# A change to a kernel

A Trainium2 kernel in raw Bass. Each change is traced through the code before it is run; then its result is given, and at the end why.

## The inputs

From the reference program:

~~~python
D_MODEL = 1024
BATCH = 1
SEQ = 512
DEPTH = 1
MIX_WIDTH = D_MODEL
SSM_WIDTH = MIX_WIDTH // 2
SSM_GROUP = 16
SSM_GROUPS = SSM_WIDTH // SSM_GROUP
SSM_STATE = 64
ATTN_WIDTH = MIX_WIDTH - SSM_WIDTH
HEAD_DIM = 64
N_Q_HEADS = ATTN_WIDTH // HEAD_DIM
N_KV_HEADS = 2
Q_PER_KV = N_Q_HEADS // N_KV_HEADS
KV_WIDTH = N_KV_HEADS * HEAD_DIM
IN_WIDTH = SSM_WIDTH + ATTN_WIDTH + 2 * KV_WIDTH
WINDOW = 128
BLOCK = 128
ROPE_DIM = HEAD_DIM // 4
ROPE_THETA = 500000.0
D_FF = -(-8 * D_MODEL // (3 * 256)) * 256
NORM_EPS = 1e-6
DT_MIN = 1e-3
DT_MAX = 1e-1
MASK_VALUE = -1e30
DEPTH_2 = 2
N_MIXERS = 2
N_ATTN_LAYERS = (DEPTH_2 + 1) // 2
N_HGRN_LAYERS = DEPTH_2 // 2
ATTN_HEAD_DIM = 64
ATTN_HEADS = D_MODEL // ATTN_HEAD_DIM
DILATED_PATTERNS = ((128, 1), (512, 4), (2048, 16))
N_GROUPS = len(DILATED_PATTERNS)
ROPE_THETA_2 = 10000.0
HGRN_EXPAND = 128
HGRN_HEADS = D_MODEL // HGRN_EXPAND
HGRN_DK = HGRN_EXPAND
HGRN_DV = D_MODEL // HGRN_HEADS
HGRN_CHUNK = 64
def setup_inputs(seed=0):
    out = dict(first_inputs(seed))
    for name, value in second_inputs(seed + 1).items():
        if name != "x":
            out[name + "_2"] = value
    return out
def setup_inputs(seed=0):
    import zlib
    import numpy as np
    out = dict(_drawn_inputs(seed))
    spreads = {}
    factors = {'ssm_lambda_re': 200.0,
     'b_glu': 5.164,
     'attn_sinks': 7.005,
     'hgrn_norm_g_2': 67.866,
     'lb_logits_2': 8.0,
     'ssm_lambda_im': 35.104,
     'ssm_log_dt': 40.856,
     'ssm_b_re': 48.376,
     'ssm_b_im': 48.768,
     'ssm_c_re': 48.768,
     'ssm_c_im': 48.928}
    for name, (base, spread) in spreads.items():
        noise = np.random.default_rng([zlib.crc32(name.encode()), seed]).standard_normal(out[name].shape)
        drawn = base * np.exp(spread * noise) if base else spread * noise
        out[name] = __import__('jax').numpy.asarray(drawn.astype(out[name].dtype))
    for name, factor in factors.items():
        out[name] = (out[name] * factor).astype(out[name].dtype)
    return out
~~~

## The kernel

This version passes the check below. Parts that the changes do not touch are left out, as marked.

~~~python
from contextlib import ExitStack
import numpy as np
import concourse.bass as bass
from concourse import mybir
P = 128
T = 512
D = 1024
DC = D // P
TB = T // P
CLASSES = 4
assert CLASSES == TB
HALF = 512
N_PAIR = 16
GW = 32
STEP = 4
CHUNKS = T // STEP
# ... lines 17 to 25 left out
SLAB = 2048
# ... lines 27 to 43 left out
        self.before = before
# ... lines 45 to 49 left out
def plan():
    rows = [("w_in", 5, 8, [2] * 5), ("w_glu", 4, 4, [2, 2]), ("w_out", 4, 8, [2, 2])]
# ... lines 52 to 70 left out
GAIN_AT = dict(zip(GAINS, np.cumsum([0] + GAIN_COLS[:-1]).tolist()))
N_GAIN = sum(GAIN_COLS)
def build(nc, w, x_in, gains_in, lam_in, sink_in, bc_in, c_in, pos_in, iota_in, const_in, freq_in, mask_in, rope2_in,
# ... lines 74 to 78 left out
    KB = 1024
# ... lines 80 to 82 left out
    XH_AT = WL_AT + 16 * KB
    XL_AT = XH_AT + 16 * KB
    H_AT = XL_AT + 16 * KB
    Y_AT = H_AT + 16 * KB
    BIG_AT = Y_AT + 16 * KB
    EX_AT = BIG_AT + 64 * KB
    used = [EX_AT]
    def at(name, offset, shape, dt=f32):
        return nc.alloc_sbuf_tensor_at(name, [P] + list(shape), dt, offset=offset)
    where = {}
    def extra(name, shape, dt=f32):
        size = int(np.prod(shape)) * (2 if dt == bf16 else 4)
        where[name] = used[0]
        used[0] += (size + 31) // 32 * 32
        return at(name, where[name], shape, dt)
# ... lines 98 to 104 left out
    hid_hi = at("hid_hi", BIG_AT, [16, T], f32r)
    hid_lo = at("hid_lo", BIG_AT + 32 * KB, [16, T], f32r)
    x_raw = at("x_raw", Y_AT, [DC, T])
    u = at("u", Y_AT, [4, STEP, CHUNKS])
    q1 = at("q1", Y_AT + 8 * KB, [4, T])
    o1_tok = at("o1_tok", BIG_AT + 16 * KB, [TB, HALF])
    mask_raw = at("mask_raw", H_AT, [6 * P])
    bc = at("bc", H_AT + 12 * KB, [4, N_PAIR, 16])
    ab_re = at("ab_re", BIG_AT, [STEP, N_PAIR, GW])
    ab_neg = at("ab_neg", BIG_AT + 8 * KB, [STEP, N_PAIR, GW])
    ca_re = at("ca_re", BIG_AT + 16 * KB, [STEP, N_PAIR, GW])
    ca_im = at("ca_im", BIG_AT + 24 * KB, [STEP, N_PAIR, GW])
    lw = at("lw", BIG_AT + 32 * KB, [2, STEP, 4, P])
    ang_low = at("ang_low", BIG_AT + 32 * KB, [N_PAIR, CHUNKS])
    ab_part = at("ab_part", BIG_AT + 32 * KB, [4, STEP, N_PAIR, 16])
    cos_c = at("cos_c", BIG_AT + 48 * KB, [N_PAIR, CHUNKS])
    sin_c = at("sin_c", BIG_AT + 56 * KB, [N_PAIR, CHUNKS])
    sq1 = at("sq1", XH_AT + 8 * KB, [4, T])
    s_re = at("s_re", XH_AT, [N_PAIR, CHUNKS])
    v_re = at("v_re", XH_AT + 8 * KB, [N_PAIR, CHUNKS])
    s_im = at("s_im", XL_AT, [N_PAIR, CHUNKS])
    v_im = at("v_im", XL_AT + 8 * KB, [N_PAIR, CHUNKS])
    k_tau = at("k_tau", H_AT, [4, STEP, P])
    k1 = at("k1", H_AT + 8 * KB, [T])
    v1 = at("v1", H_AT + 10 * KB, [T])
    v1_tok = at("v1_tok", H_AT + 12 * KB, [TB, P])
    rot1 = at("rot1", BIG_AT, [2, T])
    p1 = at("p1", BIG_AT + 4 * KB, [4, 4 * P])
    p1_t = at("p1_t", BIG_AT + 12 * KB, [2, 4 * P])
    qkv = at("qkv", BIG_AT, [2, PAIR_TILES, T])
    v_tok = at("v_tok", BIG_AT + 36 * KB, [2, GROUPS, TB, P])
    p2 = at("p2", BIG_AT + 48 * KB, [2, 4 * P])
    p2_t = at("p2_t", BIG_AT + 52 * KB, [2, 4 * P])
    o_near = at("o_near", BIG_AT + 56 * KB, [2, TB, 64])
    o_class = at("o_class", BIG_AT + 58 * KB, [2, 2, CLASSES, 66])
    o2_tok = at("o2_tok", Y_AT, [TB, D])
    hg_q = at("hg_q", BIG_AT, [2, T])
    hg_s = at("hg_s", BIG_AT + 4 * KB, [2, T])
    hg_k = at("hg_k", BIG_AT + 8 * KB, [2, T])
    hg_v = at("hg_v", BIG_AT + 12 * KB, [2, T])
    f_cum = at("f_cum", BIG_AT + 16 * KB, [2, T])
    q_dec = at("q_dec", BIG_AT + 20 * KB, [2, T])
    k_dec = at("k_dec", BIG_AT + 24 * KB, [2, T])
    hg_o = at("hg_o", BIG_AT + 32 * KB, [HG_HEADS, T])
    xo_lo = at("xo_lo", BIG_AT + 32 * KB, [HG_HEADS, T], f32r)
    xo_hi = at("xo_hi", BIG_AT + 48 * KB, [HG_HEADS, T], f32r)
# ... lines 151 to 155 left out
    ident, swap1, ones = (consts[:, n, :] for n in range(3))
# ... lines 157 to 162 left out
    lam = extra("lam", [3, N_PAIR])
    par = extra("par", [28, N_PAIR])
    power = extra("power", [2, STEP + 1, N_PAIR])
    gin = extra("gin", [2, STEP, N_PAIR])
    iota = extra("iota", [CHUNKS])
# ... lines 168 to 171 left out
    root = extra("root", [T])
    rstd = extra("rstd", [T])
    by_token = extra("by_token", [4, TB])
    tmp = extra("tmp", [4, T])
    c_re = extra("c_re", [N_PAIR, GW])
    c_im = extra("c_im", [N_PAIR, GW])
    assert used[0] <= nc.sbuf_usable_end, used[0] - nc.sbuf_usable_end
    ca_part = [at("ca_part0", where["sq"], [STEP, N_PAIR, 16]), at("ca_part1", where["tmp"] + 4 * KB, [STEP, N_PAIR, 16]),
# ... lines 180 to 185 stand in the diff
    run_mask = at("run_mask", where["rope_c"], [T])
    stat = at("stat", where["c_im"], [4, 16])
    half_glu = at("half_glu", where["c_im"] + 256, [4])[:, :]
    near_max = at("near_max", where["c_im"] + 512, [2, 2, TB])
    near_sum = at("near_sum", where["c_im"] + 576, [2, 2, TB])
    mix = at("mix", where["c_im"] + 640, [5, 2 * TB])
    o_far = at("o_far", where["root"], [2, TB, 66])
    rope_cc = at("rope_cc", where["sq"], [T])
    rope_sc = at("rope_sc", where["sq"] + 2 * KB, [T])
    lbp = at("lbp", where["c_im"] + 256, [6, HG_HEADS])
    start_mask = at("start_mask", where["rope_s"], [T])
    state = at("state", where["tmp"] + 2 * KB, [8, P])
    acc, acc_sq = tmp[:, 0, :], tmp[:, 1, :]
    m1, m2, m_class = masks[:, 0:256], masks[:, 256:512], masks[:, 512:768]
    def gain(name, c):
        return gains[:, GAIN_AT[name] + c:GAIN_AT[name] + c + 1]
    def to_classes(bank):
        return bank.rearrange("p (u r) -> p r u", r=CLASSES)
    def by_phase(bank):
        return bank.rearrange("p (c l) -> p l c", l=STEP)
    def in_classes(tile):
        return tile.rearrange("p (r u) -> p r u", r=CLASSES)
    def chunk(buf, c):
        if isinstance(c, int):
            return buf[:, c, :]
        return buf[:, ds(c, 1), :].rearrange("p a t -> p (a t)")
    ps = nc.alloc_psum_tensor("ps", [P, 8, T], f32)
    SUM, MEAN, ROW = 7, 6, 6
    O_LAST = 4
    SPREAD_MEAN = 4
    SPREAD = {"pre_mix": SUM, "ssm": 3, "post_mix": 5, "pre_ffn": 4, "post_ffn": 5,
# ... lines 217 to 219 left out
    def counts(rows):
        at_, n = {}, 0
        for name, c in rows:
            at_[name] = n
            n += c
        return at_
    XB = counts([("w_in", 8), ("w_glu", 4), ("w_out", 8), ("gate_up", 8), ("attn_in", 8), ("attn_out", 8),
# ... lines 227 to 244 left out
    PR = {name: k for k, name in enumerate(
        ["lr", "dt", "z", "k", "f", "e", "two_k", "em1", "mag", "th", "r", "r_turn", "r_hi", "r_lo", "sin", "sin_half",
         "c1", "am1", "ai", "den", "nr", "ni", "fr", "fi", "t0", "t1", "mag2", "mag4"])}
    def sem(name):
        return nc.alloc_semaphore(name)
# ... lines 250 to 256 left out
    xlo_ready = sem("xlo_ready")
# ... lines 258 to 279 left out
    consts_ready = sem("consts_ready")
# ... lines 281 to 285 left out
    sines_ready = sem("sines_ready")
    rope_ang = sem("rope_ang")
    rope_ready = sem("rope_ready")
    pads_zero = sem("pads_zero")
    ab_ready, ca_ready = sem("ab_ready"), sem("ca_ready")
    lw_done, lw_ready = sem("lw_done"), sem("lw_ready")
    kt_done, kt_ready, kt_zero = sem("kt_done"), sem("kt_ready"), sem("kt_zero")
    angle_ready, table_ready = sem("angle_ready"), sem("table_ready")
# ... lines 294 to 299 stand in the diff
    vt1_done, vt1_ready = sem("vt1_done"), sem("vt1_ready")
    kr1_swap, kr1_ready = sem("kr1_swap"), sem("kr1_ready")
    qr1_swap, qr1_ready = sem("qr1_swap"), sem("qr1_ready")
    s1_done = sem("s1_done")
    max1_ready = sem("max1_ready")
    p1_ready = sem("p1_ready")
    p1t_done, p1t_ready = sem("p1t_done"), sem("p1t_ready")
    o1_done, o1_ready = sem("o1_done"), sem("o1_ready")
# ... lines 308 to 363 left out
    def next_width(st, c):
        own = c < len(st.body) - 1 or st.trips > 1
        after = [s for s in STAGES.values() if s.before is st] if c == len(st.body) - 1 else []
# ... lines 367 to 377 left out
    def run(eng, st, body):
        if st.trips == 1:
            body(0, False)
        elif st is LAST:
# ... lines 382 to 387 left out
    with nc.Block() as block:
# ... lines 389 to 418 left out
            for c in range(DC):
                sp.wait_ge(result_ready, c + 1)
                sp.dma_start(out[:, c, :], h[:, c, :]).then_inc(out_done, 16)
            sp.wait_ge(out_done, 16 * DC)
        @block.gpsimd
        def _(pool):
            for pads in (ab_re, ab_neg, ca_re, ca_im):
                last = pool.memset(pads[:, :, :, :], 0.0)
# ... lines 427 to 432 stand in the diff
                    last = pool.tensor_tensor(acc_sq if c else acc, y[:, c, :], y[:, c, :], ALU.mult)
                    if c:
                        pool.drain()
                        last = pool.tensor_tensor(acc, acc, acc_sq, ALU.add)
                    if c < DC - 2:
                        pool.drain()
                last.then_inc(acc_ready, 1)
            def send(pa, old):
# ... lines 441 to 443 left out
                pool.sem_inc(sums_sent, 1)
# ... lines 445 to 454 left out
        def _(pe):
# ... lines 456 to 474 left out
            def bank_read(st, t):
                before = st.before
                if before is None:
# ... lines 478 to 529 left out
            def out_chunk(st, xs, c, k):
                slot = (st.slab0 + c) % 2
                pe.wait_ge(xlo_ready, XB[st.name] + k + 1)
# ... lines 533 to 544 left out
            def dense(name, operand=None, xs=None, hid=None, beside=None, begun=0):
                st = STAGES[name]
                if name in PAIRED:
                    read_out(st.before, st)
                    first_pair(st, xlo_ready, XB[operand], beside)
# ... lines 550 to 553 left out
                if operand or hid is not None:
                    first_slab(st, xs, hid_ready if hid is not None else xlo_ready,
                               hid if hid is not None else XB[operand], None, range(begun, st.kc))
# ... lines 557 to 566 left out
            def sum_chunk(name, n, c):
# ... lines 568 to 571 left out
                token_sum(SUM, sq[:, j % 2, :], c == 0, c == n - 1).then_inc(sq_used, 1)
# ... lines 573 to 577 left out
            def spread(bank, column):
                for b in range(TB):
                    last = pe.transpose(ps[:, bank, b * P:(b + 1) * P], column[:, b:b + 1].to_broadcast([P, P]), ident)
# ... lines 581 to 584 left out
            def row_sum(name, k):
# ... lines 586 to 588 left out
                pe.matmul(ps[:, SUM, :], ones, sq[:, (SB[name] + k) % 2, :], start=k == 0, stop=k == DC - 1).then_inc(sq_used, 1)
            def turn_row(nth):
                pe.wait_ge(row_ready, nth)
                for b in range(TB):
                    last = pe.matmul(ps[:, ROW, b:b + 1], root[0:1, b * P:(b + 1) * P], one[0:1, :], start=b == 0, stop=True,
                                     skip_group_check=True)
                last.then_inc(row_turned, 1)
            def acc_sum(name):
                pe.wait_ge(root_ready, SK[name])
                pe.wait_ge(acc_ready, ACC[name] + 1)
                token_sum(SUM, acc, True, False)
                pe.wait_ge(sq_ready, SB[name] + 1)
                token_sum(SUM, sq[:, SB[name] % 2, :], False, True).then_inc(sq_used, 1)
                spread_rstd(name)
            def turn_input(part):
                j, n = divmod(part, 2)
                if part == 0:
                    pe.wait_ge(ab_ready, 1)
                if j:
                    pe.wait_ge(lw_ready, 2 * j + n - 1)
                ab = (ab_re, ab_neg)[n]
                for i in range(4):
                    last = pe.transpose(ps[:, 2 + n, i * P:(i + 1) * P],
# ... lines 612 to 624 stand in the diff
                pe.wait_ge(wlo_ready, st.slab0 + c + 1)
                for m in range(2):
                    t = 2 * c + m
                    if t >= len(W_IN_BANKS):
                        pe.wait_ge(tile_free["dve"], t + 1 - len(W_IN_BANKS))
                    o = ps[:, W_IN_BANKS[t % len(W_IN_BANKS)], :]
                    for k in range(st.kc):
                        a, nth = (m * st.kc + k) * P, m * st.kc + k
                        if c == 1 and nth == 3:
                            spread_rstd("pre_mix")
                        if c == 4 and TURN_FROM <= nth < TURN_FROM + 2 * STEP:
# ... lines 636 to 640 left out
            pe.wait_ge(consts_ready, 16)
            st = STAGES["w_in"]
            first_slab(st, None, xlo_ready, XB["w_in"], lambda k: sum_chunk("pre_mix", DC, k))
            for c in range(1, 5):
                w_in_slab(c)
            def ssm_in(bt):
                if bt:
                    pe.wait_ge(bu_free, bt)
                for ii in range(2):
                    i = 2 * bt + ii
                    for n in range(2):
                        for l in range(STEP):
                            for q in range(4):
                                rows, at_ = slice(GW * q, GW * q + GW), 2 * P * n + P * ii
                                last = pe.matmul(ps[:, 2 + q, at_:at_ + P], lw[rows, n, l, i, :], u[rows, i, l, :],
                                                 start=l == 0, stop=l == STEP - 1)
                last.then_inc(bu_done, 1)
            def ssm_direct(i):
                if i >= 2:
                    pe.wait_ge(pre_gelu, i - 1)
                for tau in range(STEP):
                    pe.matmul(ps[:, (6, SUM)[i % 2], P * tau:T], k_tau[:, i, tau, :],
                              u[:, i, 0:STEP - tau, :].rearrange("p l c -> p (l c)"), start=tau == 0, stop=False,
                              skip_group_check=True)
            def ssm_out(i):
                for l in range(STEP):
                    for ca, v in ((ca_re, v_re), (ca_im, v_im)):
                        for q in range(4):
                            last = pe.matmul(ps[GW * q:GW * q + GW, (6, SUM)[i % 2], P * l + 1:P * l + P],
                                             ca[:, l, 4 * i + q, :], v[:, 4 * i + q, 0:CHUNKS - 1], start=False,
                                             stop=l == STEP - 1 and ca is ca_im, skip_group_check=True)
                last.then_inc(yssm_done, 1)
            def turn_tokens1():
# ... lines 674 to 677 left out
                for b in range(TB):
                    last = pe.transpose(ps[:, 0, b * P:(b + 1) * P], v1[:, b * P:(b + 1) * P], ident)
                last.then_inc(vt1_done, 1)
            pe.wait_ge(lw_ready, 2 * STEP)
            pe.wait_ge(tile_free["dve"], STAGES["w_in"].tiles - 2)
            ssm_in(0)
            direct_weights()
            pe.wait_ge(kt_ready, 1)
            pe.wait_ge(root_ready, SK["pre_mix"] + 1)
            ssm_direct(0)
            ssm_direct(1)
            ssm_in(1)
# ... lines 690 to 695 stand in the diff
                    ssm_out(2 * bt + ii)
                if bt == 0:
                    turn_tokens1()
            pe.wait_ge(mask_ready, 1)
            pe.wait_ge(vt1_ready, 1)
            pe.wait_ge(kr1_ready, 1)
            glu_st = STAGES["w_glu"]
# ... lines 703 to 712 left out
            def turn1(s):
                i, hh, b, n = STEPS1[s]
                pe.wait_ge(p1_ready, s + 1)
                if s == 0:
                    pe.wait_ge(pre_gelu, 4)
                if s >= 2:
                    pe.wait_ge(p1t_ready, s - 1)
                for m in range(2):
                    for j in range(n):
                        last = pe.transpose(ps[:, (5, SUM)[s % 2], (m * n + j) * P:(m * n + j + 1) * P],
                                            p1[:, s % 4, (2 * m + j) * P:(2 * m + j + 1) * P], ident)
                last.then_inc(p1t_done, 1)
            def glu_part(s):
                for unit in range(GLU_FROM[s], GLU_FROM[s + 1]):
                    t, k = divmod(unit, glu_st.kc)
                    slot = (glu_st.slab0 + t // 2) % 2
                    if unit == 0:
                        pe.wait_ge(xlo_ready, XB["w_glu"] + glu_st.kc)
# ... lines 731 to 748 left out
            def values1(s):
# ... lines 750 to 753 left out
                for m in range(2):
                    for j in range(n):
                        last = pe.matmul(ps[:, 6, 64 * m:64 * m + 64], p1_t[:, s % 2, (m * n + j) * P:(m * n + j + 1) * P],
                                         v1_tok[:, b + 1 - n + j, 64 * hh:64 * hh + 64], start=j == 0, stop=j == n - 1)
# ... lines 758 to 772 left out
            first_slab(STAGES["w_out"], None, xlo_ready, XB["w_out"], chunks=range(2))
            pe.wait_ge(o1_scaled, TB)
            for c in range(4):
                for b in range(TB):
                    last = pe.transpose(ps[:, 4 + c, b * P:(b + 1) * P], o1_tok[:, b, c * P:(c + 1) * P], ident)
# ... lines 778 to 795 left out
            def scores2(pa, old, b):
# ... lines 797 to 799 left out
                for hh in range(2):
                    rows = slice(64 * hh, 64 * hh + 64)
                    pe.matmul(ps[:, 2 + hh, 0:near * P], qkv[rows, old, 0, b * P:(b + 1) * P],
                              qkv[rows, old, 1, (b + 1 - near) * P:(b + 1) * P], start=True, stop=True)
                for g in range(1, GROUPS):
                    for hh in range(2):
                        rows = slice(64 * hh, 64 * hh + 64)
                        last = pe.matmul(ps[:, 2 + hh, (1 + g) * P:(2 + g) * P], qkv[rows, old, 3 * g, b * P:(b + 1) * P],
# ... lines 808 to 868 left out
            def turn_output(c, bank):
                if c == 0:
                    pe.wait_ge(vtok_ready, 3 * HEAD_PAIRS)
                elif c < DC - 1:
                    pe.wait_ge(xlo_ready, XB["attn_out"] + c)
# ... lines 874 to 902 left out
            def dense_normed(name, part, layer, xs=None, hid=None, operand=None, begun=0):
# ... lines 904 to 911 left out
                for t in range(4 if paired else st.body[0], DC):
# ... lines 913 to 923 left out
                    for k in range(st.kc):
                        if (t, k) == shift_point:
                            pe.wait_ge(root_ready, SK[mean])
                            pe.wait_ge(y_ready, out + 1)
                            pe.matmul(ps[:, SUM, :], ones, y[:, 0, :], start=True, stop=True).then_inc(acc_summed, 1)
# ... lines 929 to 943 left out
                token_sum(SUM, sq[:, j % 2, :], False, True).then_inc(sq_used, 1)
# ... lines 945 to 1031 left out
            def first_triple():
                pe.wait_ge(whi_ready, st.slab0 + 1)
                for c, k in TRIPLE_ORDER:
                    slot, js = (st.slab0 + c) % 2, (0, 1) if c == 0 else (2,)
                    if c == 0:
                        pe.wait_ge(xhi_ready, XB["hgrn_in"] + k + 1)
# ... lines 1038 to 1049 left out
                    if c == 0:
                        pe.wait_ge(xlo_ready, XB["hgrn_in"] + k + 1)
# ... lines 1052 to 1071 left out
        def _(act):
            small = [(lam, lam_in), (sink, sink_in), (freq, freq_in),
                     (pos, pos_in), (iota, iota_in), (bc, bc_in), (c_re, c_in[:, 0]), (c_im, c_in[:, 1]),
# ... lines 1075 to 1077 left out
            act.dma_start(consts[:, :, :], const_in).then_inc(consts_ready, 16)
# ... lines 1079 to 1081 left out
            def split_hi(st, c, i, unready=False):
# ... lines 1083 to 1088 left out
                act.activation(w_hi[:, slot, 0:width], raw[:, slot, 0:width], ACT.Copy).then_inc(whi_ready, 1)
            def part_hi(event, c, src, scale=1.0):
                act.activation(chunk(x_hi, c), src, ACT.Copy, scale=scale).then_inc(xhi_ready, 1)
# ... lines 1092 to 1096 left out
            def take_root(name, n, width, e=0):
# ... lines 1098 to 1101 left out
                act.activation(root4, ps[:, SUM, 0:TB], ACT.Sqrt, bias=eps[:, e:e + 1], scale=1.0 / width) \
                   .then_inc(root_ready, 1)
            act.wait_ge(raw_ready[0], 16)
            act.activation(w_hi[:, 0, :], raw[:, 0, :], ACT.Copy).then_inc(whi_ready, 1)
            act.wait_ge(gains_ready, 16)
            for c in range(DC):
                if c % 4 == 0:
                    act.wait_ge(x_ready[c // 4], 16)
                part_hi("w_in", c, x_raw[:, c, :], gain("g_pre_mix", c))
# ... lines 1111 to 1118 left out
            act.activation(par[:, PR["sin"], :], par[:, PR["r"], :], ACT.Sin)
            act.activation(par[:, PR["sin_half"], :], par[:, PR["r"], :], ACT.Sin, scale=0.5).then_inc(sines_ready, 1)
            def sin_cos(co, si, angle, unit):
                act.activation(co, angle, ACT.Abs, scale=unit)
                act.activation(si, angle, ACT.Sin, scale=unit)
                act.drain()
# ... lines 1125 to 1127 left out
            act.activation(masks[:, :], mask_raw[:, :], ACT.Copy)
            act.activation(ident_b[:, :], ident, ACT.Copy).then_inc(mask_ready, 1)
            split_hi(w_in, 2, 0)
            act.wait_ge(angle_ready, 1)
            sin_cos(cos_c[:, :, :], sin_c[:, :, :], sin_c[:, :, :], 2 * PI_IN).then_inc(table_ready, 1)
            split_hi(w_in, 3, 0)
            split_hi(w_in, 4, 0)
            for j in range(STEP):
                for n, sign in enumerate((1.0, -1.0)):
                    act.wait_ge(lw_done, 2 * j + n + 1)
                    act.activation(lw[:, n, STEP - 1 - j, :, :].rearrange("p a c -> p (a c)"), ps[:, 2 + n, :],
                                   ACT.Copy, scale=sign).then_inc(lw_ready, 1)
            act.wait_ge(kt_zero, 1)
            act.wait_ge(kt_done, 1)
            for q in range(4):
                rows = slice(GW * q, GW * q + GW)
# ... lines 1144 to 1156 stand in the diff
            def gate(c, i):
                act.wait_ge(tile_done, st.tile0 + 2 * c + 2 + 4 * i)
                act.wait_ge(tile_free["dve"], st.free0 + 2 * c - 2 + 4 * i)
                act.wait_ge(gains_ready, 16)
                act.activation(tmp[:, c, :], ps[:, GLU_BANKS[2 * c + 1], :], ACT.Tanh, bias=half_glu[:, 2 * i + c:2 * i + c + 1],
                               scale=0.5)
                act.drain()
                act.activation(tmp[:, c, :], tmp[:, c, :], ACT.Copy, bias=0.5, scale=0.5).then_inc(gate_ready, 1)
# ... lines 1165 to 1167 left out
            act.activation(half_glu, gains[:, GAIN_AT["b_glu"] + 4:GAIN_AT["b_glu"] + 8], ACT.Copy, scale=0.5)
            act.drain()
# ... lines 1170 to 1185 left out
            def row_square(b):
                act.wait_ge(o1_ready, 13 + b)
                act.drain()
# ... lines 1189 to 1197 left out
            act.drain()
# ... lines 1199 to 1205 left out
            for c in range(4):
                act.wait_ge(o1t_done, c + 1)
                part_hi("w_out", 4 + c, ps[:, 4 + c, :], gain("g_attn", c))
# ... lines 1209 to 1230 left out
            for c in range(DC):
                act.wait_ge(y_ready, YB["res_mix"] + c + 1)
                part_hi("gate_up", c, h[:, c, :], gain("g_pre_ffn", c))
                square("pre_ffn", c, h[:, c, :])
            act.wait_ge(sq_used, SB["pre_ffn"] + DC)
            act.activation(root[0:1, :], ps[0:1, SUM, :], ACT.Copy).then_inc(row_ready, 1)
# ... lines 1237 to 1239 left out
            for n in range(2):
                def gated(st, c, i, n=n):
# ... lines 1242 to 1247 left out
                    act.activation(chunk(hid_hi, k), tmp[:, 3, :], ACT.Copy).then_inc(hid_half, 1)
# ... lines 1249 to 1260 left out
            def attention(p, sub, i, project, attend):
                old, pa = 1 - sub, p - 1
                for j in range(10):
                    if first(p) and j == 0:
                        split_hi(st, 1, 0)
                    if project and j <= 8 and j % 2 == 0 and not (first(p) and j <= 2):
# ... lines 1267 to 1270 left out
                        act.activation(w_hi[:, n0 % 2, :], raw[:, n0 % 2, :], ACT.Copy).then_inc(whi_ready, 1)
# ... lines 1272 to 1293 left out
                    if project and j <= 8:
# ... lines 1295 to 1299 left out
                        if j % 3 != 2:
# ... lines 1301 to 1304 left out
                            for a in range(4):
                                to, at_ = 32 * a, 32 * (a ^ 1)
# ... lines 1307 to 1314 left out
            def value_out(p, sub, t):
                act.wait_ge(vt2_done, 3 * p + t // 3 + 1)
                act.activation(v_tok[:, sub, t // 3, :, :].rearrange("p a c -> p (a c)"), ps[:, 7, :],
                               ACT.Copy).then_inc(vtok_ready, 1)
# ... lines 1319 to 1332 left out
            def hidden(key):
                def body(st, c, i):
                    for m in range(2):
# ... lines 1336 to 1340 left out
                        act.drain()
                        act.activation(chunk(hid_hi, k), tmp[:, t % 2, :], ACT.Square).then_inc(hid_half, 1)
                return body
            def flat_trips(st, body):
                paired = st.name in OUT_PAIRED
                if paired:
# ... lines 1347 to 1349 left out
                    for half, done in enumerate((half_hi, whi_ready)):
                        cols = slice(SLAB // 2 * half, SLAB // 2 * half + SLAB // 2)
                        act.activation(w_hi[:, slot, cols], raw[:, slot, cols], ACT.Copy).then_inc(done, 1)
# ... lines 1353 to 1359 left out
            def normed_out(name, layer, part):
# ... lines 1361 to 1363 left out
                def body(c, i):
                    for m in range(st.body[c]):
                        t = st.cum[c] + m + st.cum[-1] * i
                        if t == shift:
                            act.wait_ge(acc_summed, nth + 1)
                            act.activation(root[:, :], ps[:, SUM, :], ACT.Copy, scale=1.0 / P).then_inc(root_ready, 1)
# ... lines 1370 to 1397 left out
            def split_next(hd, par, i, n):
# ... lines 1399 to 1403 left out
                act.activation(w_hi[:, slot, 0:width], raw[:, slot, 0:width], ACT.Copy).then_inc(whi_ready, 1)
# ... lines 1405 to 1412 left out
            def step(hd, par, i, project, attend):
# ... lines 1414 to 1434 left out
                if attend:
                    act.wait_ge(oh_done, a + 1)
                    act.activation(sq[:, 0, :], ps[:, SUM if project else O_LAST, :], ACT.Square).then_inc(sq_ready, 1)
                if project:
                    act.wait_ge(tile_done, st.tile0 + 3 * hd + 3)
                    act.activation(hg_v[:, par, :], banks[2], ACT.Copy).then_inc(tile_free["act"], 1)
# ... lines 1441 to 1445 left out
            def head_hi(hd):
                act.wait_ge(oh_ready, hd + 1)
                act.activation(chunk(xo_hi, hd), chunk(hg_o, hd), ACT.Copy).then_inc(xhi_ready, 1)
# ... lines 1449 to 1459 left out
        def _(dve):
            tt, ts, stt, settle = dve.tensor_tensor, dve.tensor_scalar, dve.scalar_tensor_tensor, dve.drain
# ... lines 1462 to 1468 left out
            def second_lo(name, half):
                n0 = STAGES[name].slab0 + 1
                slot = n0 % 2
                cols = slice(SLAB // 2 * half, SLAB // 2 * half + SLAB // 2)
# ... lines 1473 to 1476 left out
            def next_lo(st, half):
                slot, cols = st.slab0 % 2, slice(SLAB // 2 * half, SLAB // 2 * half + SLAB // 2)
# ... lines 1479 to 1482 left out
            def part_lo(event, c, src):
                dve.wait_ge(xhi_ready, XB[event] + c + 1)
                tt(chunk(x_lo, c), src, chunk(x_hi, c).bitcast(f32), ALU.subtract).then_inc(xlo_ready, 1)
            def part_lo_gain(event, c, src, scale):
                dve.wait_ge(xhi_ready, XB[event] + c + 1)
                stt(x_lo[:, c, :], src, scale, x_hi[:, c, :].bitcast(f32), ALU.mult, ALU.subtract).then_inc(xlo_ready, 1)
# ... lines 1489 to 1500 left out
            tt(w_lo[:, 0, :], raw[:, 0, :], w_hi[:, 0, :].bitcast(f32), ALU.subtract).then_inc(wlo_ready, 1)
# ... lines 1502 to 1541 left out
            stt(col("em1"), col("two_k"), -1.0, col("t0"), ALU.add, ALU.add)
            ts(col("k"), col("th"), float(1 / TWO_PI), ROUND, ALU.mult, ALU.add)
            settle()
            ts(col("mag"), col("em1"), 1.0, None, ALU.add)
            ts(col("k"), col("k"), ROUND, None, ALU.subtract)
# ... lines 1547 to 1549 left out
            ts(col("r"), col("r"), PI_IN, -PI_IN, ALU.min, ALU.max)
            settle()
            ts(col("r_turn"), col("r"), float(1 / TWO_PI), None, ALU.mult).then_inc(turn_ready, 1)
            settle()
            ts(col("t1"), col("r_turn"), 65536.0, ROUND, ALU.mult, ALU.add)
            dve.tensor_copy(col("r_lo"), col("r"))
            settle()
            ts(col("r_hi"), col("t1"), ROUND, 1 / 65536.0, ALU.subtract, ALU.mult)
            settle()
            reduce_turns(col("r_lo"), col("r_hi"), 0)
            ts(col("r_lo"), col("r_lo"), float(1 / TWO_PI), None, ALU.mult).then_inc(turn_ready, 1)
            dve.tensor_copy(tmp[:, 1, :], pos[:, :])
            settle()
            ts(tmp[:, 1, :], tmp[:, 1, :], freq[:, 0:1], None, ALU.mult)
            settle()
            ts(tmp[:, 0, :], tmp[:, 1, :], float(1 / TWO_PI), ROUND, ALU.mult, ALU.add)
            settle()
            ts(tmp[:, 0, :], tmp[:, 0, :], ROUND, None, ALU.subtract)
            settle()
            reduce_turns(tmp[:, 1, :], tmp[:, 0, :], 0)
            ts(tmp[:, 1, :], tmp[:, 1, :], PI_IN, -PI_IN, ALU.min, ALU.max).then_inc(rope_ang, 1)
            def input_powers():
                dve.wait_ge(sines_ready, 1)
                tt(col("c1"), col("sin_half"), col("sin_half"), ALU.mult)
                tt(col("ai"), col("mag"), col("sin"), ALU.mult)
                settle()
                stt(col("c1"), col("c1"), -2.0, col("mag"), ALU.mult, ALU.mult)
# ... lines 1577 to 1590 left out
                tt(col("ni"), col("ni"), col("t0"), ALU.subtract)
# ... lines 1592 to 1598 left out
                ts(power[:, 0, 1, :], col("am1"), 1.0, None, ALU.add)
# ... lines 1600 to 1606 left out
                tt(power[:, 0, 2, :], col("t0"), col("t1"), ALU.subtract)
                ts(power[:, 1, 2, :], col("den"), 2.0, None, ALU.mult)
# ... lines 1609 to 1611 left out
                product(gin[:, 0, :, :], gin[:, 1, :, :], (power[:, 0, 0:STEP, :], power[:, 1, 0:STEP, :]),
                        col("fr"), col("fi"), STEP)
            def product(out_re, out_im, many, one_re, one_im, n):
                parts = [tmp[:, 2, 64 * k:64 * k + n * N_PAIR].rearrange("p (j a) -> p j a", j=n) for k in range(4)]
                one_re, one_im = (one.unsqueeze(1).to_broadcast([P, n, N_PAIR]) for one in (one_re, one_im))
# ... lines 1617 to 1621 left out
                tt(out_re, parts[0], parts[1], ALU.subtract)
                tt(out_im, parts[2], parts[3], ALU.add)
                settle()
            def by_power(table):
                return table.unsqueeze(3).to_broadcast([P, STEP, N_PAIR, 16])
            def each_power(n):
                return bc[:, n, :, :].unsqueeze(1).to_broadcast([P, STEP, N_PAIR, 16])
            def input_matrix():
# ... lines 1630 to 1634 left out
                for g in range(2):
                    rows, cols = slice(64 * g, 64 * g + 64), slice(16 * g, 16 * g + 16)
                    tt(ab_re[rows, :, :, cols], ab_part[rows, 0], ab_part[rows, 1], ALU.subtract)
                    last = stt(ab_neg[rows, :, :, cols], ab_part[rows, 2], -1.0, ab_part[rows, 3], ALU.mult, ALU.subtract)
                settle()
                dve.sem_inc(ab_ready, 1)
            def output_matrix():
                p_re, p_im = by_power(power[:, 0, 1:STEP + 1]), by_power(power[:, 1, 1:STEP + 1])
                dve.wait_ge(rope_ready, 1)
                tt(ca_part[0][:, :, :, :], p_re, each_power(0), ALU.mult)
                tt(ca_part[1][:, :, :, :], p_im, each_power(1), ALU.mult)
                tt(ca_part[2][:, :, :, :], p_im, each_power(0), ALU.mult)
                settle()
                for g in range(2):
                    rows, cols = slice(64 * g, 64 * g + 64), slice(16 * g, 16 * g + 16)
                    tt(ca_re[rows, :, :, cols], ca_part[0][rows], ca_part[1][rows], ALU.subtract)
                settle()
                tt(ca_part[0][:, :, :, :], p_re, each_power(1), ALU.mult)
# ... lines 1653 to 1659 stand in the diff
            r_hi, r_lo, r_turn = (col(n).unsqueeze(2).to_broadcast([P, N_PAIR, CHUNKS]) for n in ("r_hi", "r_lo", "r_turn"))
            ang, turns, low = sin_c[:, :, :], cos_c[:, :, :], ang_low[:, :, :]
            def angles_begin():
                tt(turns, steps, r_turn, ALU.mult)
                tt(ang, steps, r_hi, ALU.mult)
                settle()
                ts(turns, turns, ROUND, None, ALU.add)
                tt(low, steps, r_lo, ALU.mult)
                settle()
            def angles_end():
                stt(turns, turns, ROUND, ang, ALU.subtract, ALU.subtract)
                settle()
                tt(ang, low, turns, ALU.subtract)
                settle()
                ts(ang, ang, 0.5, -0.5, ALU.min, ALU.max).then_inc(angle_ready, 1)
# ... lines 1675 to 1677 left out
            def take(t):
                dve.wait_ge(tile_done, t + 1)
                bank = ps[:, W_IN_BANKS[t % len(W_IN_BANKS)], :]
                if t < 4:
                    tt(u[:, t, :, :], by_phase(bank), by_phase(rstd[:, :]), ALU.mult).then_inc(tile_free["dve"], 1)
# ... lines 1683 to 1694 left out
            input_powers()
            take(4)
            take(5)
            split_lo(st, 3, 0)
            input_matrix()
            take(6)
            take(7)
            split_lo(st, 4, 0)
# ... lines 1703 to 1716 stand in the diff
                some = slice(8 * bt, 8 * bt + 8)
                re, im = (ps[:, 2:6, 2 * P * n:2 * P * n + 2 * P].rearrange("p q (s c) -> p q s c", s=2) for n in range(2))
                cos, sin, out_re, out_im, more_re, more_im = (
                    buf.rearrange("p (s q) c -> p q s c", s=2) for buf in
                    (cos_c[:, some, :], sin_c[:, some, :], v_re[:, some, :], v_im[:, some, :], part_re[:, :, :], part_im[:, :, :]))
                dve.wait_ge(table_ready, 1)
                dve.wait_ge(bu_done, bt + 1)
                tt(out_re, re, cos, ALU.mult)
                tt(more_re, im, sin, ALU.mult)
                tt(out_im, im, cos, ALU.mult)
                tt(more_im, re, sin, ALU.mult).then_inc(bu_free, 1)
                settle()
                tt(out_re, out_re, more_re, ALU.add)
                tt(out_im, out_im, more_im, ALU.subtract)
                settle()
                for pr in range(8 * bt, 8 * bt + 8):
                    mag = par[:, PR["mag4"], pr:pr + 1].to_broadcast([P, CHUNKS])
# ... lines 1734 to 1739 stand in the diff
                    flat(buf[:, some, :]) for buf in (cos_c, sin_c, s_re, s_im, v_re, v_im))
# ... lines 1741 to 1753 stand in the diff
            demodulate(1)
            def rotate1(tile, bank, n):
                tt(rot1[:, n % 2, :], ps[:, bank, :], rope_s[:, :], ALU.mult)
                tt(tile, tile, rope_c[:, :], ALU.mult)
                settle()
                return tt(tile, tile, rot1[:, n % 2, :], ALU.add)
# ... lines 1760 to 1776 stand in the diff
                at_ = GAIN_AT["b_glu"] + 2 * i + c
                stt(y[:, 2 * i + c, :], ps[:, GLU_BANKS[2 * c], :], gains[:, at_:at_ + 1], tmp[:, c, :], ALU.add,
                    ALU.mult).then_inc(tile_free["dve"], 2)
                settle()
                dve.sem_inc(y_ready, 1)
            def maximum1(s):
                i, hh, b, n = STEPS1[s]
# ... lines 1784 to 1789 left out
                stt(st_[:, 2:4], st_[:, 0:2], 0.125, sinks, ALU.mult, ALU.max)
                settle()
                ts(st_[:, 4:6], st_[:, 2:4], -1.0, None, ALU.mult)
                tt(st_[:, 6:8], sinks, st_[:, 2:4], ALU.subtract).then_inc(max1_ready, 1)
            def scale1(s):
# ... lines 1795 to 1801 left out
                for m in range(2):
                    at_ = 256 * i + 128 * m + 64 * hh
                    last = ts(o1_tok[:, b, at_:at_ + 64], ps[:, 6, 64 * m:64 * m + 64], st_[:, 12 + m:13 + m], None, ALU.mult)
# ... lines 1805 to 1807 left out
            part_lo("w_glu", 3, tmp[:, 3, :])
            rotate_q1(2)
            for s in range(16):
# ... lines 1811 to 1814 left out
                dve.tensor_copy(p1_t[:, s % 2, 0:2 * n * P], ps[:, (5, SUM)[s % 2], 0:2 * n * P]).then_inc(p1t_ready, 1)
# ... lines 1816 to 1827 left out
            def merge(c):
                stt(y[:, c, :], y[:, c, :], gain("g_ssm", c), scale, ALU.mult, ALU.mult).then_inc(merge_ready, 1)
# ... lines 1830 to 1836 left out
            for b in range(TB):
                ts(o1_tok[:, b, :], o1_tok[:, b, :], rstd4[:, b:b + 1], None, ALU.mult).then_inc(o1_scaled, 1)
# ... lines 1839 to 1843 left out
            for c in range(4):
                part_lo_gain("w_out", 4 + c, ps[:, 4 + c, :], gain("g_attn", c))
# ... lines 1846 to 1868 left out
            def keep(t, bank):
                ts(chunk(y, t), bank, 1.0, None, ALU.mult).then_inc(tile_free["dve"], 1)
            def keep_and_tell(t, bank):
                ts(chunk(y, t), bank, 1.0, None, ALU.mult).then_inc(tile_free["dve"], 1)
                settle()
                dve.sem_inc(y_ready, 1)
            def add_and_tell(t, bank):
                tt(chunk(y, t), bank, chunk(y, t), ALU.add).then_inc(tile_free["dve"], 1)
                settle()
                dve.sem_inc(y_ready, 1)
            def residual(t, bank):
                stt(chunk(y, t), chunk(h, t), ALPHA, bank, ALU.mult, ALU.add).then_inc(tile_free["dve"], 1)
            def residual_and_tell(t, bank):
                residual(t, bank)
                settle()
                dve.sem_inc(y_ready, 1)
            def post_norm(name, g, after):
                scale = invert(name)
                for c in range(DC):
                    stt(y[:, c, :], y[:, c, :], gain(g, c), scale, ALU.mult, ALU.mult)
# ... lines 1889 to 1907 left out
            for n in range(2):
                def gated(st, c, i, n=n):
                    k = c + 2 * i
                    for m in range(2):
# ... lines 1912 to 1917 left out
                        if m == 0:
                            dve.sem_inc(gate_scaled, 1)
# ... lines 1920 to 1923 left out
                    tt(chunk(hid_lo, k), tmp[:, 3, :], chunk(hid_hi, k).bitcast(f32), ALU.subtract).then_inc(hid_ready, 1)
# ... lines 1925 to 1928 left out
            def join(pair, sub):
                def flat(buf):
                    return buf.rearrange("p h b -> p (h b)")
# ... lines 1932 to 1942 left out
                tt(mixed, lows, far_max, ALU.subtract).then_inc(mix_half, 1)
# ... lines 1944 to 1963 left out
            def attention(p, sub, i, project, attend):
                old, pa = 1 - sub, p - 1
                for j in range(10):
# ... lines 1967 to 1972 left out
                    if attend and j in (1, 3, 5, 7):
# ... lines 1974 to 1977 left out
                        dve.sem_inc(s2_seen, 1)
# ... lines 1979 to 1985 left out
                        ts(o_class[:, old, :, b, 64], st_[:, 2:4], -0.125, None, ALU.mult).then_inc(max2_ready, 1)
# ... lines 1987 to 2006 left out
                    if project and j >= 1 and (j - 1) % 3 != 2:
# ... lines 2008 to 2012 left out
                        cos, sin = (rope_c, rope_s) if j < 4 else (rope_cc, rope_sc)
# ... lines 2014 to 2038 left out
            def normed_out(name, layer, part):
# ... lines 2040 to 2042 left out
                def third_lo(half):
                    slot, cols = st.slab0 % 2, slice(SLAB // 2 * half, SLAB // 2 * half + SLAB // 2)
# ... lines 2045 to 2062 left out
                def body(c, i):
                    for m in range(st.body[c]):
# ... lines 2065 to 2067 left out
                        if t < shift and part == "mix":
                            stt(y[:, t, :], h[:, t, :], ALPHA, bank, ALU.mult, ALU.add).then_inc(tile_free["dve"], 1)
# ... lines 2070 to 2072 left out
                        dve.sem_inc(y_ready, 1)
# ... lines 2074 to 2087 left out
                        if t == DC - 2:
                            dve.sem_inc(folded, 1)
# ... lines 2090 to 2100 left out
            def layer_norm(layer, part, n, after):
# ... lines 2102 to 2104 left out
                ts(mean4, ps[:, MEAN, 0:TB], 1.0 / D, None, ALU.mult).then_inc(mean4_ready, 1)
# ... lines 2106 to 2109 left out
                stt(var4, ps[:, SUM, 0:TB], 1.0 / D, var4, ALU.mult, ALU.subtract).then_inc(var4_ready, 1)
# ... lines 2111 to 2150 left out
            tt(lbp[:, 3, :], l1, lbp[:, 4, :], ALU.subtract).then_inc(lb_half, 1)
# ... lines 2152 to 2167 left out
            def head_lo(hd):
                dve.wait_ge(xhi_ready, XB["hgrn_out"] + hd + 1)
                tt(chunk(xo_lo, hd), chunk(hg_o, hd), chunk(xo_hi, hd).bitcast(f32), ALU.subtract).then_inc(xlo_ready, 1)
            def finish(a, bank):
                dve.wait_ge(root_ready, SK["head0"] + a + 1)
                dve.reciprocal(rstd[:, :], root[:, :]).then_inc(rstd_ready, 1)
# ... lines 2174 to 2176 left out
            def step(hd, par, project, attend):
# ... lines 2178 to 2196 left out
                if project:
# ... lines 2198 to 2211 left out
                    stt(k_dec[:, par, :], hg_k[:, par, :], rest_, f_run[:, :], ALU.mult, ALU.mult).then_inc(dec_ready, 1)
# ... lines 2213 to 2269 left out
def layout(a):
# ... lines 2271 to 2275 left out
    rows = w_out[HALF:].reshape(2, 4, 64, D).transpose(1, 0, 2, 3).reshape(HALF, D)
# ... lines 2277 to 2321 left out
    b_re, b_im, c_re, c_im = (a["ssm_b_re"][0], a["ssm_b_im"][0], a["ssm_c_re"][0].transpose(0, 2, 1),
# ... lines 2323 to 2339 left out
~~~

## The check

Each version is built for the chip and then run in the instruction-level simulator with its race detector on. The run must end, and the outputs must be finite and agree with the reference within bounds. A version can fail by a data race, a semaphore race, a deadlock, NaN or inf, wrong values, a read of memory that it has not written, or a refusal by the build. The simulator fills memory that was never written with NaN and refuses most reads of bytes that still belong to an earlier tile. The race detector takes semaphore waits and drains, with what follows from them, as order. Queue order serves between TensorE's matmuls and transposes, except in the row-tile case below; on another engine it does not order a compute instruction's write after an earlier compute instruction's read, whatever the distance. It also counts as data races, when nothing orders them, two engines on one PSUM bank and 32-partition quadrant, reads included; two matmuls from different row tiles of one tiling mode into one bank and quadrant; and two Pool instructions in which different Q7 cores both read or both write the same 16 partitions, the cores being counted from each operand's start partition. A wait on an engine's compute instruction covers its earlier compute instructions. Most reads of SBUF or PSUM bytes last written under another tensor's name are refused, padding included.

## Change 1, to the kernel above

~~~diff
--- before.py
+++ after.py
@@ -180,6 +180,8 @@
                at("ca_part2", where["tmp"], [STEP, N_PAIR, 16])]
     part_re = at("part_re", where["tmp"], [N_PAIR // 2, CHUNKS])
     part_im = at("part_im", where["tmp"] + 4 * KB, [N_PAIR // 2, CHUNKS])
+    pool_part = at("pool_part", BIG_AT + 8 * KB, [N_PAIR // 2, CHUNKS])
+    d_diag = at("d_diag", where["root"], [4, P])
     pos = at("pos", where["tmp"], [T], i32)
     swapped = at("swapped", where["tmp"] + 2 * KB, [2, T])
     a_mask = at("a_mask", where["c_re"], [T])
@@ -294,6 +296,8 @@
     bu_done = sem("bu_done")
     bu_free = sem("bu_free")
     v_ready = sem("v_ready")
+    scanned, v_im_ready = sem("scanned"), sem("v_im_ready")
+    diag_ready = sem("diag_ready")
     yssm_done = sem("yssm_done")
     pre_gelu = sem("pre_gelu")
     gate_ready = sem("gate_ready")
@@ -427,6 +431,16 @@
             last.then_inc(pads_zero, 1)
             pool.wait_ge(mask_ready, 1)
             pool.memset(k_tau[:, :, :, :], 0.0).then_inc(kt_zero, 1)
+            def flat(buf):
+                return buf.rearrange("p a c -> p (a c)")
+            cos, sin, re, im, out_im = (flat(buf[:, 0:8, :]) for buf in (cos_c, sin_c, s_re, s_im, v_im))
+            more_im = flat(pool_part[:, :, :])
+            pool.wait_ge(kt_done, 1)
+            pool.wait_ge(scanned, 1)
+            pool.tensor_tensor(out_im, im, cos, ALU.mult)
+            pool.tensor_tensor(more_im, re, sin, ALU.mult)
+            pool.drain()
+            pool.tensor_tensor(out_im, out_im, more_im, ALU.add).then_inc(v_im_ready, 1)
             def accumulate(name, event):
                 for c in range(DC - 1):
                     pool.wait_ge(y_ready, YB[event] + c + 1)
@@ -612,13 +626,18 @@
                                         ab[:, j, 4 * i:4 * i + 4, :].rearrange("p a c -> p (a c)"), ident)
                 last.then_inc(lw_done, 1)
             def direct_weights():
+                pe.wait_ge(diag_ready, 1)
                 for i in range(4):
                     for tau in range(STEP):
+                        at_ = GW * (STEP * i + tau)
                         for ab, cc in ((ab_re, c_re), (ab_neg, c_im)):
                             for q in range(4):
-                                at_ = GW * (STEP * i + tau)
                                 last = pe.matmul(ps[GW * q:GW * q + GW, 6, at_:at_ + GW], ab[:, tau, 4 * i + q, :],
-                                                 cc[:, 4 * i + q, :], start=cc is c_re, stop=cc is c_im)
+                                                 cc[:, 4 * i + q, :], start=cc is c_re, stop=cc is c_im and tau > 0)
+                        if tau == 0:
+                            for q in range(4):
+                                last = pe.matmul(ps[GW * q:GW * q + GW, 6, at_:at_ + GW], ident[:, GW * q:GW * q + GW],
+                                                 d_diag[:, i, GW * q:GW * q + GW], start=False, stop=True)
                 last.then_inc(kt_done, 1)
             def w_in_slab(c):
                 slot = (st.slab0 + c) % 2
@@ -690,6 +709,7 @@
             pe.wait_ge(ca_ready, 1)
             for bt in range(BATCHES):
                 pe.wait_ge(v_ready, bt + 1)
+                pe.wait_ge(v_im_ready, bt + 1)
                 for ii in range(2):
                     if bt:
                         ssm_direct(2 * bt + ii)
@@ -1144,13 +1164,18 @@
                 last = act.activation(k_tau[rows, :, :, rows],
                                       ps[rows, 6, :].rearrange("p (i j c) -> p i j c", i=4, j=STEP), ACT.Copy)
             last.then_inc(kt_ready, 1)
-            act.wait_ge(vt1_done, 1)
-            act.activation(v1_tok[:, :, :].rearrange("p a c -> p (a c)"), ps[:, 0, :], ACT.Copy).then_inc(vt1_ready, 1)
             for i in range(4):
-                act.wait_ge(pre_gelu, i + 1)
-                if i >= 2:
+                if i == 2:
+                    act.wait_ge(vt1_done, 1)
+                    act.activation(v1_tok[:, :, :].rearrange("p a c -> p (a c)"), ps[:, 0, :], ACT.Copy).then_inc(vt1_ready, 1)
+                act.wait_ge(yssm_done, i + 1)
+                if i < 2:
+                    act.wait_ge(v_ready, 2)
+                else:
                     act.wait_ge(xlo_ready, XB["w_glu"] + i - 1)
-                act.activation(tmp[:, 2 + i % 2, :], tmp[:, i % 2, :], ACT.Gelu_apprx_tanh)
+                act.activation(tmp[:, 2 + i % 2, :].rearrange("p (c l) -> p l c", l=STEP),
+                               ps[:, (6, SUM)[i % 2], :].rearrange("p (l c) -> p l c", l=STEP), ACT.Gelu_apprx_tanh) \
+                   .then_inc(pre_gelu, 1)
                 act.drain()
                 part_hi("w_glu", i, tmp[:, 2 + i % 2, :])
             st = STAGES["w_glu"]
@@ -1653,7 +1678,7 @@
                 settle()
                 for g in range(2):
                     rows, cols = slice(64 * g, 64 * g + 64), slice(16 * g, 16 * g + 16)
-                    tt(ca_im[rows, :, :, cols], ca_part[0][rows], ca_part[2][rows], ALU.add)
+                    stt(ca_im[rows, :, :, cols], ca_part[0][rows], -1.0, ca_part[2][rows], ALU.mult, ALU.subtract)
                 settle()
                 dve.sem_inc(ca_ready, 1)
             steps = iota[:, :].unsqueeze(1).to_broadcast([P, N_PAIR, CHUNKS])
@@ -1703,14 +1728,11 @@
             output_matrix()
             take(8)
             take(9)
+            dve.wait_ge(consts_ready, 16)
+            for c in range(4):
+                last = ts(d_diag[:, c, :], ident, gain("d", c), None, ALU.mult)
+            last.then_inc(diag_ready, 1)
             settle()
-            def ssm_chunk(c):
-                dve.wait_ge(yssm_done, c + 1)
-                if c >= 2:
-                    dve.wait_ge(xlo_ready, XB["w_glu"] + c - 1)
-                stt(by_phase(tmp[:, c % 2, :]), u[:, c, :, :], gain("d", c),
-                    ps[:, (6, SUM)[c % 2], :].rearrange("p (l c) -> p l c", l=STEP), ALU.mult, ALU.add) \
-                    .then_inc(pre_gelu, 1)
             def flat(buf):
                 return buf.rearrange("p a c -> p (a c)")
             def modulate(bt):
@@ -1734,6 +1756,7 @@
                     for v, s in ((v_re, s_re), (v_im, s_im)):
                         dve.tensor_tensor_scan(s[:, pr, :], mag, v[:, pr, :], 0.0, ALU.mult, ALU.add)
                 settle()
+                dve.sem_inc(scanned, 1)
             def demodulate(bt):
                 some = slice(8 * bt, 8 * bt + 8)
                 cos, sin, re, im, out_re, out_im = (
@@ -1741,13 +1764,14 @@
                 more_re, more_im = flat(part_re[:, :, :]), flat(part_im[:, :, :])
                 tt(out_re, re, cos, ALU.mult)
                 tt(more_re, im, sin, ALU.mult)
-                tt(out_im, im, cos, ALU.mult)
-                tt(more_im, re, sin, ALU.mult)
-                settle()
-                tt(out_re, out_re, more_re, ALU.subtract)
-                stt(out_im, out_im, -1.0, more_im, ALU.mult, ALU.subtract)
-                settle()
-                dve.sem_inc(v_ready, 1)
+                if bt:
+                    tt(out_im, im, cos, ALU.mult)
+                    tt(more_im, re, sin, ALU.mult)
+                settle()
+                if bt:
+                    tt(out_im, out_im, more_im, ALU.add).then_inc(v_im_ready, 1)
+                tt(out_re, out_re, more_re, ALU.subtract).then_inc(v_ready, 1)
+                settle()
             modulate(0)
             demodulate(0)
             modulate(1)
@@ -1760,17 +1784,13 @@
             def rotate_q1(c):
                 dve.wait_ge(qr1_swap, c + 1)
                 rotate1(q1[:, c, :], Q1_BANKS[c], c).then_inc(qr1_ready, 1)
-            ssm_chunk(0)
-            ssm_chunk(1)
             dve.wait_ge(kr1_swap, 1)
             rotate1(k1[:, :], 3, 1).then_inc(kr1_ready, 1)
             rotate_q1(0)
             part_lo("w_glu", 0, tmp[:, 2, :])
             part_lo("w_glu", 1, tmp[:, 3, :])
-            ssm_chunk(2)
             rotate_q1(1)
             part_lo("w_glu", 2, tmp[:, 2, :])
-            ssm_chunk(3)
             glu_st = STAGES["w_glu"]
             def glu(c, i):
                 dve.wait_ge(gate_ready, c + 1 + 2 * i)
~~~

### Trace

1. The hunks, in order.
 - Allocations: `pool_part` (BIG_AT+8K, 8x128 f32 = 4096 bytes) and `d_diag` (on `root`, 2048 bytes). Neither grows `used[0]`.
 - Semaphores `scanned`, `v_im_ready`, `diag_ready`.
 - Pool: three `tensor_tensor` on batch 0, after waits on `kt_done` and `scanned`.
 - PE: `direct_weights` waits `diag_ready` and adds a diagonal matmul at tau 0, bank 6. The batch loop also waits `v_im_ready`.
 - ACT: Gelu reads bank 6 or 7 directly and increments `pre_gelu`; the `v1_tok` copy moves to i == 2.
 - DVE: `ca_im` negated, `d_diag` built, `ssm_chunk` gone, `scanned` incremented, imaginary half of `demodulate` only for bt = 1.

2. Is the sign consistent? Before, v_im = -(im·cos) - re·sin, with ca_im = p0 + p2. Now v_im = im·cos + re·sin, both in Pool's batch 0 and DVE's batch 1, with ca_im = -p0 - p2. The product is unchanged. `stt(..., -1.0, ..., ALU.mult, ALU.subtract)` gives exactly that.

3. Does the diagonal matmul compute D·u? For i, q, lhsT is `ident[:, 32q:32q+32]` and rhs is `d_diag[:, i, 32q:32q+32]`. Output row a, column b is d[32q+a] where a == b, else 0. It lands in columns 32·(4i) for tau 0. ACT copies it into the block diagonal of `k_tau[:, i, 0]`, so `ssm_direct` adds d·u for all four phases. Flags: each quadrant gets start on `c_re`, then `c_im` and the identity add at the same columns, with no other start in that quadrant between them. The bits behave as needed, since a start clears bits and not data already finished.

4. `d_diag` bytes and order. DVE writes four 128-column parts, `last.then_inc(diag_ready, 1)`, and PE waits for it. The wait covers the earlier three. `consts_ready` is waited first. `gain("d", c)` needs the gains: ACT waited `gains_ready` before `part_hi("w_in")`, and DVE's `part_lo_gain` waits `xhi_ready`. Uses of `root` between are in left-out lines; nothing printed reads it before ACT's later row writes.

5. Can the new waits deadlock? PE waits `diag_ready` after `ssm_in(0)`; DVE reaches the diagonal after `take(9)`, whose tile PE has already issued. Pool waits `kt_done` (PE, no Pool dependence other than the earlier `pads_zero`) and `scanned` (DVE `modulate(0)`, needs `bu_done` 1). ACT at i = 0 waits `yssm_done` 1 and `v_ready` 2. `v_ready` 2 needs `bu_done` 2 from `ssm_in(1)`, issued before the batch loop. PE's `ssm_direct(2)` waits `pre_gelu` 1, `ssm_direct(3)` waits 2; ACT gives those without batch 1's output. At i = 2, `vt1_done` comes from `turn_tokens1`, placed before PE's batch 1. No cycle appears in the printed lines.

6. ACT's buffers. `part_im` covers tmp[2] and tmp[3]. Gelu i = 0 and 1 write there after `v_ready` 2, whose instruction is DVE's last subtract and covers the adds before it. For i = 2 and 3, `xlo_ready` XB+1 and XB+2 show that `part_lo` has read tmp[2], tmp[3]. The bank is released by `pre_gelu` attached to the Gelu itself. All these operands are legal for ScalarE.

7. `pool_part` bytes. They are the first half of `ab_neg`. Its last readers are PE's transposes and `direct_weights`; `pool.wait_ge(kt_done, 1)` covers them. Pool writes all 1024 elements before reading them, after `pool.drain()`. Operands are all in SBUF. Later, `p1` slots 2 and 3 sit on BIG_AT+8K..12K, but PE's second-batch wait of 2 needs Pool's increment as well.

8. Pool against DVE's batch 1. Pool touches tiles 0..7 of `s_re`, `s_im`, `v_im`; `modulate(1)` and `demodulate(1)` write tiles 8..15. DVE's scan of batch 0 precedes `scanned`, following a drain. `scanned` reaches 1 by batch 0's increment and 2 by batch 1's, both from DVE in order, so Pool's wait of 1 is met by the first.

9. Who raises `v_im_ready`? There are two increments in all. One is Pool's, `pool.tensor_tensor(out_im, out_im, more_im, ALU.add).then_inc(v_im_ready, 1)`, for batch 0. The other is DVE's, `if bt: tt(out_im, out_im, more_im, ALU.add).then_inc(v_im_ready, 1)`, for batch 1. PE waits for 1 at bt = 0. Is DVE's increment ordered after Pool's, or after PE's wait?
 DVE's path after `scanned`: real half of `demodulate(0)`, `v_ready` 1, then `modulate(1)`, which waits `table_ready` and `bu_done` 2. The latter comes from `ssm_in(1)`, which waits `bu_free` 1 only, and is issued by PE before the `v_im_ready` wait. Then come the scans, `scanned` 2, and `demodulate(1)`, which waits for nothing. None of these depends on Pool or on PE passing its first wait.

10. So both increments can be outstanding at once, and PE's `wait_ge(v_im_ready, 1)` can be met by either engine. If DVE's comes first, `ssm_out(0)` reads `v_im[:, 0:4, ...]` while Pool may still be writing it. `v_ready` 1 gives no help, since DVE raises it without Pool. By durations Pool probably finishes first: three operations of 1024 elements against DVE's long second batch with sixteen scans. Time is not an order, though; the Trainium skill describes the engines as independent processors that synchronise only through semaphores.

11. A consequence of the same gap: ACT's `part_hi("w_glu", 0)` writes `x_hi` chunk 0, the bytes of `s_re`, after `yssm_done` 1. That leans on PE's ambiguous wait, so Pool's read of `s_re` is also left unproved at that point. At bt = 1 the wait of 2 needs both increments and is unambiguous.

12. Weighing. Arithmetic, space, operands and waits otherwise hold. The fault is the shared counter `v_im_ready`, with increments from Pool and DVE that nothing orders and a wait at 1 that either can satisfy. It exists on every schedule as a matter of ordering, and it is met at the first batch's wait. The unordered accesses of `v_im` and `s_re` follow from it and rank second. The forecast is a semaphore race.

Verdict before the run: it fails with a semaphore race (chance of passing: 8 in 100).

### Result

The version failed with a semaphore race.

~~~text
SemaphoreRace: DVE (I-10381) increments semaphore 158:v_im_ready from 1 to 2 and is not ordered after PE (I-1537)'s wait for it >= 1, which can be met by Pool (I-784) (incremented it to 1) and also by this update: on hardware the wait may pass after either.
~~~

## Trying a fix

Steps 9 and 10 found it: DVE (I-10381) raises `v_im_ready` from 1 to 2 unordered after PE (I-1537)'s wait for 1 and after Pool (I-784)'s increment. Making Pool its sole producer suffices, since DVE's `v_ready` increment already covers batch 1's add.

~~~diff
--- before.py
+++ after.py
@@ -710,5 +710,5 @@
             for bt in range(BATCHES):
                 pe.wait_ge(v_ready, bt + 1)
-                pe.wait_ge(v_im_ready, bt + 1)
+                pe.wait_ge(v_im_ready, 1)
                 for ii in range(2):
                     if bt:
@@ -1770,5 +1770,5 @@
                 settle()
                 if bt:
-                    tt(out_im, out_im, more_im, ALU.add).then_inc(v_im_ready, 1)
+                    tt(out_im, out_im, more_im, ALU.add)
                 tt(out_re, out_re, more_re, ALU.subtract).then_inc(v_ready, 1)
                 settle()
~~~

With one increment, Pool's, a wait for 1 can be met only by the finished `v_im` of batch 0. At batch 1, `v_ready` 2 comes from the real subtract, which follows the imaginary add on DVE, so the wait covers both. PE's wait also puts Pool's reads of `s_re` and `s_im` before the later chunk writes. No wait exceeds its count. The remaining risk is a second fault in left-out lines, such as uses of `root` or the moved `v1_tok` copy. Chance of passing: 85 in 100.

The patched version passed the check.

The run confirms that one incrementer for `v_im_ready` is enough; the patched version was not run on a chip. The patch cures the fault and gives up no part of the change. The wait of 1 at the second batch asks for nothing new; separate semaphores for the two engines would also do. That PE's wait puts Pool's reads of `s_re` and `s_im` before "the later chunk writes" rests on left-out allocations of `x_hi` and `x_lo`.

## Why change 1 failed

The deciding rule is the check's on semaphores: an increment that a wait did not count, but by which it can also be met, must be ordered after that wait, or after the increments that it counted. Before the change DVE alone computed both halves of `demodulate` and raised `v_ready` after `settle()`, so its own order kept the counts apart.

A run on a chip could give wrong values. The Trainium skill's architecture overview says engines run in parallel and synchronize only through semaphores, so if DVE came first, `ssm_out(0)` could read `v_im` before Pool finished it. DVE has a whole batch left to do and Pool three operations, so that order is not the expected one, but nothing rules it out. Neither version was run on a chip.

The trace in hindsight. The forecast was right, and steps 9 and 10 decided it. The order in the message, Pool first and then DVE, fits step 10's guess about durations. One sentence of step 9 is too strong: "None of these depends on Pool". PE reaches `ssm_in(1)` only after `pe.wait_ge(kt_ready, 1)`, and ACT raises `kt_ready` after `act.wait_ge(kt_zero, 1)`, which Pool's `k_tau` memset raises. That memset comes before Pool's three operations, so it does not order DVE's increment after Pool's, and the conclusion stands.

Step 11's second fault, `part_hi("w_glu", 0)` over `s_re`, rests on the left-out allocation of `x_hi`; the patched version does not have it, since its wait at 1 can be met only by Pool's last instruction. Steps 3 to 8 closed their doubts on `d_diag`, deadlock, `tmp` and `pool_part`, and the passing run agrees where it keeps their lines. Step 6's `v_ready` on the last subtract is kept. Step 7's wait of 2 on `v_im_ready` is gone, Pool's last instruction being covered by the wait of 1. Step 4's closing of `root` and of the gains leaned partly on left-out lines.

To carry over. When more than one engine raises a semaphore, list every increment and ask, for each wait below the total, whether each increment that the wait did not count is ordered after that wait or after the increments that the wait counted. If one is ordered after neither and the wait can also be met by it, that wait does not tell which engine has finished.
